# A change to a kernel

A Trainium2 kernel in raw Bass. Each change is traced through the code before it is run; then its result is given, and at the end why.

## The inputs

From the reference program:

~~~python
D_MODEL = 1024
BATCH = 1
SEQ = 512
DEPTH = 1
D_MIX = D_MODEL
MLA_HEADS = 4
MLA_NOPE = 128
MLA_ROPE = 64
MLA_QK = MLA_NOPE + MLA_ROPE
MLA_V = 128
MLA_Q_LORA = 384
MLA_KV_LORA = 256
DIFF_HEADS = 4
DIFF_DQK = 64
DIFF_DV = 2 * DIFF_DQK
IN_MLA = MLA_Q_LORA + MLA_KV_LORA + MLA_ROPE
IN_DIFF_Q = DIFF_HEADS * 2 * DIFF_DQK
IN_DIFF_V = DIFF_HEADS * DIFF_DV
IN_COLS = IN_MLA + 2 * IN_DIFF_Q + IN_DIFF_V
ROPE_THETA = 10000.0
Q_BLOCK = 128
RMS_EPS = 1e-6
PEER_HEADS = 8
PEER_NKEYS = 128
PEER_EXPERTS = PEER_NKEYS * PEER_NKEYS
PEER_DK_HALF = 128
PEER_TOPK = 16
PEER_CHUNK = 128
ADA_INIT = 0.2
DEPTH_2 = 2
N_A_LAYERS = DEPTH_2 // 2
N_B_LAYERS = DEPTH_2 - N_A_LAYERS
EPS = 1e-6
EXPAND = 2
CONV_D = EXPAND * D_MODEL
CONV_WIDTH = 3
N_HEADS = 16
HEAD_DIM = D_MODEL // N_HEADS
N_KV_GROUPS = 4
HEADS_PER_GROUP = N_HEADS // N_KV_GROUPS
ATTN_D = N_HEADS * HEAD_DIM
KV_D = N_KV_GROUPS * HEAD_DIM
N_BRANCH = 3
N_KV_STREAMS = 6
ROT_DIM = HEAD_DIM // 4
CMP_BLOCK = 32
def setup_inputs(seed=0):
    out = dict(first_inputs(seed))
    for name, value in second_inputs(seed + 1).items():
        if name != "x":
            out[name + "_2"] = value
    return out
def setup_inputs(seed=0):
    import zlib
    import numpy as np
    out = dict(_drawn_inputs(seed))
    spreads = {}
    factors = {'norm1_g': 8.0,
     'mla_q_lat_g': 8.0,
     'mla_w_q_up': 3.76,
     'mla_kv_lat_g': 8.0,
     'mla_q_g': 8.0,
     'mla_k_g': 8.0,
     'diff_q_g': 8.0,
     'diff_k_g': 8.0,
     'diff_lq1': 62.761,
     'diff_lk1': 6.235,
     'diff_lq2': 5.731,
     'diff_lk2': 2.947,
     'diff_subln_g': 8.0,
     'norm2_g': 8.0,
     'a_norm_2': 5.342,
     'kv_norm_2': 64.0,
     'cmp_pos_k_2': 58.207,
     'cmp_pos_v_2': 30.624,
     'b_norm_2': 64.0,
     'final_norm_2': 29.814}
    for name, (base, spread) in spreads.items():
        noise = np.random.default_rng([zlib.crc32(name.encode()), seed]).standard_normal(out[name].shape)
        drawn = base * np.exp(spread * noise) if base else spread * noise
        out[name] = __import__('jax').numpy.asarray(drawn.astype(out[name].dtype))
    for name, factor in factors.items():
        out[name] = (out[name] * factor).astype(out[name].dtype)
    return out
~~~

## The kernel

This version passes the check below. Parts that the changes do not touch are left out, as marked.

~~~python
from contextlib import ExitStack
import numpy as np
import concourse.bass as bass
from concourse import mybir
ALU = mybir.AluOpType
ACT = mybir.ActivationFunctionType
F32 = mybir.dt.float32
F32R = mybir.dt.float32r
U32 = mybir.dt.uint32
BF16 = mybir.dt.bfloat16
AX_X = mybir.AxisListType.X
P = 128
S = 512
TB = S // P
D = 1024
DC = D // P
# ... lines 17 to 22 left out
PEER_H, NKEYS, TOPK = 8, 128, 16
HP = PEER_H * 2
HK = PEER_H * TOPK
CONV_D = 2048
CC = CONV_D // P
NSA_H, GROUPS, HD = 16, 4, 64
CMP_BLOCK, CMP_STRIDE, CMP_HID = 32, 16, 256
# ... lines 30 to 36 stand in the diff
SLOT = 1024
SLOTS = 4
AHEAD = 2
GT = 32
EG = 4
# ... lines 42 to 45 left out
DENSE = slice(FETCHED, S)
# ... lines 47 to 50 left out
for _name, _n in (("ada_b", 48), ("norm1", 8), ("norm2", 8), ("a_norm", 8), ("kv_norm", 8),
                  ("b_norm", 8), ("final", 8), ("q_lat", 3), ("kv_lat", 2), ("q_nope", 1), ("q_pe", 1),
# ... lines 53 to 60 left out
for _name, _n in (("ident", P), ("ones", P), ("ones64", P), ("rot64", P), ("rot16", P), ("iota", P),
                  ("mask16", P), ("cos", S), ("sin", S),
                  ("cmp_add", TB * NCP), ("cmp_mul", TB * NCP), ("eps", len(EPS_N))):
# ... lines 64 to 75 left out
    def up(self, name, key=None, by=1):
        self.count[name] = self.count.get(name, 0) + by
        if key is not None:
            assert (name, key) not in self.value, (name, key)
            self.value[name, key] = self.count[name]
        return self.sem(name), by
    def at(self, name, key):
        return self.sem(name), self.known[name, key] if self.known else 0
# ... lines 84 to 95 left out
        before, self.frees[k] = self.frees.get(k, ()), freed
# ... lines 97 to 105 left out
    def wait_ge(self, sem, value):
        if self.seen.get(sem.name, 0) < value:
            self.seen[sem.name] = value
            self.e.wait_ge(sem, value)
# ... lines 110 to 121 left out
HALVES = (slice(0, 64), slice(64, 128))
HEAD_TASKS = [("kn", 0, 3)]
# ... lines 124 to 129 left out
ATTEND_TASKS = [(h, qb, 3 if qb < TB - 1 or h < MLA_H else 6) for h in range(MLA_H + DIFF_H) for qb in range(TB)]
# ... lines 131 to 146 left out
    for tb in range(TB):
# ... lines 148 to 207 left out
def build(nc, ins, out):
    with ExitStack() as ctx:
# ... lines 210 to 228 left out
        arena_r = nc.alloc_sbuf_tensor_at("arena_r", [P, ARENA], F32R, offset=nc.lookup_mloc(arena).addr)
# ... lines 230 to 233 left out
        up, at, now = events.up, events.at, events.now
# ... lines 235 to 242 left out
        ident, ones = const("ident"), const("ones")
# ... lines 244 to 254 left out
        act_hl = [(act_r[:, c, 0, :], act_r[:, c, 1, :]) for c in range(DC)]
        act_dense = [(hi[:, DENSE], lo[:, DENSE]) for hi, lo in act_hl]
        y_tok, h_tok = act_f[:, :, 0, 0:P], act_f[:, :, 1, 0:P]
        def bank_of(key):
            return banks_mem[:, banks.of(key), :]
# ... lines 260 to 263 left out
        PLAN, first = [], {}
# ... lines 265 to 274 left out
        width = [ins[name].shape[2] for name, _ in PLAN]
        def weight(n, c, per=DC):
            size = width[n] // per
            return [weights_r[:, n % (AHEAD + 1), k, c * size:(c + 1) * size] for k in range(2)]
# ... lines 279 to 284 left out
        def three(w, x):
            return [(w[0], x[0]), (w[0], x[1]), (w[1], x[0])]
        pos = [0]
        def view(n, *dims, mem=None):
            a = (arena if mem is None else mem)[:, pos[0]:pos[0] + n]
            pos[0] += n
            assert pos[0] <= ARENA, pos[0]
            if len(dims) == 2:
                return a.rearrange("p (a b) -> p a b", a=dims[0])
            if len(dims) >= 3:
                names = "abcd"[:len(dims)]
                return a.rearrange(f"p ({' '.join(names)}) -> p {' '.join(names)}", **dict(zip(names, dims)))
            return a
# ... lines 298 to 309 left out
        pos[0] = head_end
# ... lines 311 to 316 left out
        pos[0] = lists_at
# ... lines 318 to 322 left out
        pos[0] = 0
# ... lines 324 to 337 left out
        stage_at = pos[0]
        stage_mem = [view(GT * P, P, GT) for _ in range(2)]
        assert pos[0] <= lists_at
        pos[0] = stage_at
        keys = view(HP * P, HP, P)
        query_mem, score_mem = view(2 * S, 2, S), view(3 * S, 3, S)
        pos[0] = 0
        gate_mem = [view(EG * DT, DT // GT, EG, GT) for _ in range(2)]
        coef_mem = view((EG + 2) * 2 * DT, EG + 2, 2, DT, mem=arena_r)
        down_mem = view((EG + 2) * 2 * SLOT, EG + 2, 2, SLOT, mem=arena_r)
        assert pos[0] <= v_at
        pos[0] = v_at
        v_raw = view(2 * SLOT, 2, SLOT)
        conv_y = arena_r[:, 0:2 * CC * S].rearrange("p (s c t) -> p s c t", s=2, c=CC)
        conv_hl = [(conv_y[:, 0, c, :], conv_y[:, 1, c, :]) for c in range(CC)]
        pos[0] = 2 * CC * S
        padded_mem, work_mem = view(2 * (S + 2), 2, S + 2), view(8 * S, 8, S)
        pos[0] = 0
        k_slc, k_win = view(GROUPS * S, GROUPS, S), view(GROUPS * S, GROUPS, S)
        v_sw = view(TB * S, TB, S)
        kcmp = view(GROUPS * NCP, GROUPS, NCP)
        vcmp = view(GROUPS * GROUPS * HD, GROUPS, GROUPS * HD)
        gate_rows = view(TB * 48, TB, 48)
        hidden = view(4 * P, 4, P)
        bias_cols = view(4)
        after_kv = pos[0]
        strm_at = pos[0]
        strm = [[view(GROUPS * STREAM, GROUPS, STREAM, mem=arena_r) for _ in range(2)] for _ in range(2)]
        strm_all = arena_r[:, strm_at:pos[0]].bitcast(F32).rearrange("p (a n) -> p a n", n=STREAM)
# ... lines 367 to 376 stand in the diff
        gates4 = gate_rows.rearrange("p t (h b) -> p t h b", b=3)
        turned2_mem = view(2 * TB * S, 2, TB, S)
        probs2_mem = [*(rope_mem[:, k, :] for k in range(4)), cmp_mem[0][0]]
        pos[0] = 0
        result = view(DC * S, DC, S)
        spans, a = {}, 0
        factors = {}
        for name, n, factor in (("norm1", 8, D ** 0.5), ("norm2", 8, D ** 0.5), ("a_norm", 8, D ** 0.5),
                                ("kv_norm", 8, D ** 0.5), ("b_norm", 8, D ** 0.5), ("final", 8, D ** 0.5),
                                ("q_lat", 3, Q_LORA ** 0.5), ("kv_lat", 2, KV_LORA ** 0.5),
                                ("q_nope", 1, NOPE ** 0.5 * (NOPE + ROPE) ** -0.5),
                                ("q_pe", 1, ROPE ** 0.5 * (NOPE + ROPE) ** -0.5),
                                ("k_nope", 1, NOPE ** 0.5), ("k_pe", 1, ROPE ** 0.5),
                                ("dq", 1, 1.0), ("dk", 1, DIFF_DQK ** 0.5),
# ... lines 391 to 398 stand in the diff
            if kind == "qn":
                return ("q_up", i), QC, ones, NOPE, "q_nope", [(q_nope[:, i, :], slice(0, P))]
            if kind == "qp":
                return ("q_up", MLA_H + i), QC, const("ones64"), ROPE, "q_pe", [(q_pe[:, i, :], slice(0, P))]
            if kind == "kp":
                return None, 2, const("ones64"), ROPE, "k_pe", [(k_pe[HALVES[j], j, :], HALVES[j]) for j in range(2)]
            if kind == "dq":
                return None, 6 + i, const("ones64"), DIFF_DQK, "dq", [(q_diff[:, i, :], slice(0, P))]
            return (None, 10 + i, const("ones64"), DIFF_DQK, "dk",
                    [(k_diff[HALVES[j], 2 * i + j, :], HALVES[j]) for j in range(2)])
        def head_done(kind, i):
            source, n, *_ = head(kind, i)
            return ("head", (kind, i)) if source else ("lin", n)
# ... lines 412 to 430 left out
        def sync_program(e):
# ... lines 432 to 438 left out
            def weights_to(n):
                while loaded[0] < min(n, len(PLAN)):
                    i = loaded[0]
                    name, j = PLAN[i]
                    raw(("w", i), ins[name][j], ("lo", (("w", i), len(pieces(width[i])) - 1)))
                    loaded[0] += 1
# ... lines 445 to 485 left out
            blocks = iter(range(0, NKEYS, EG))
            def gates_next():
                i = next(blocks, None)
                if i is not None:
# ... lines 490 to 493 left out
                    e.dma_start(gate_mem[k].rearrange("p b i t -> p b (i t)"), src).then_inc(*up(f"gates{k}_in", i, 16))
            used = place["peer_u", STASHED[-1]] + 1
            for step in dense_steps():
                if step == ("coef", 0):
                    for n in (DT // GT - 2, DT // GT - 1):
                        w.wait_ge(*at(f"gates{n % 2}_out", n))
# ... lines 500 to 519 left out
            w.wait_ge(*at("res", ("x3", DC - 1)))
            e.dma_start(pe_cols, ins["cmp_pos"]).then_inc(*up("pos_in", 0, 16))
# ... lines 522 to 527 left out
        def tensor_program(e):
            w = Waits(e)
            def bank(key, *freed, hold=False):
                k, before = banks.take(key, *freed, hold=hold)
                for ev in before:
                    w.wait_ge(*at(*ev))
                return banks_mem[:, k, :]
            def split_in(key, n):
                for ev in made(key, n):
                    w.wait_ge(*at(*ev))
            def group(out_, pairs, start=True, stop=True):
                for n, (a, b) in enumerate(pairs):
                    last = e.matmul(out_, a, b, start=start and n == 0, stop=stop and n == len(pairs) - 1)
                return last
            def linear(n, key, acts, act_key, *freed, chunk=0, chunks=1, hold=False):
# ... lines 543 to 549 left out
                last.then_inc(*up("lin", n))
            def begin(n0, keys_, acts, act_key, freed):
                into = [bank(key, *f, hold=key == ("head", "kp", 0)) for key, f in zip(keys_, freed)]
                for c in range(DC):
                    for j, b in enumerate(into):
# ... lines 555 to 557 left out
                        if c == DC - 1:
                            last.then_inc(*up("lin", n0 + j))
            def linear_tokens(n0, n_chunks, key, act_key, freed):
                into = [bank((key, tb), freed(tb)) for tb in range(TB)]
                for s in range(n_chunks):
# ... lines 563 to 565 left out
                    for tb, b in enumerate(into):
                        rows = slice(tb * P, (tb + 1) * P)
# ... lines 568 to 570 left out
                    last.then_inc(*up("lin", n0 + s))
# ... lines 572 to 583 left out
            e.matmul(bank("lam", ("lam_copy", 0))[:, 0:2], ones, lam[:, 0:2], start=True, stop=True).then_inc(*up("lam_sum", 0))
# ... lines 585 to 590 left out
            for t, s in skew([x[2] for x in HEAD_TASKS]):
                kind, i, _ = HEAD_TASKS[t]
# ... lines 593 to 598 left out
                source, n, ones_, _, _, _ = head(kind, i)
                if s == 0 and source:
# ... lines 601 to 605 left out
                    group(b, [(wt[:, c, :], lats[of][c]) for c in range(n)]).then_inc(*up("head", (kind, i)))
# ... lines 607 to 621 left out
            for tb in range(TB):
                b = bank(("v_mla", tb), ("v_copy", ("mla", tb)))
                group(b, [(lats["kv"][c][:, tb * P:(tb + 1) * P], wv[:, c, :]) for c in range(KVC)]).then_inc(
# ... lines 625 to 643 left out
            for t, s in skew([x[2] for x in ATTEND_TASKS]):
                h, qb, _ = ATTEND_TASKS[t]
# ... lines 646 to 689 left out
            for step in gate_steps():
# ... lines 691 to 699 left out
                elif step[0] == "key" and step[2] == 1:
# ... lines 701 to 704 left out
                    for tb in range(TB):
                        rows = slice(tb * P, (tb + 1) * P)
# ... lines 707 to 726 left out
            for step in dense_steps():
# ... lines 728 to 737 left out
                elif step[0] == "down":
                    i0, c = step[1:]
                    b = bank(("down", i0, c), ("res", ("down", i0, c)))[:, 0:DT]
                    for i in range(i0, i0 + EG):
# ... lines 742 to 745 left out
                        last = group(b, three(halves, coef), start=i == i0, stop=i == i0 + EG - 1)
# ... lines 747 to 753 left out
            begin(n0, [("conv", 0, k) for k in range(3)], act_hl, "x2", [[x] for x in conv_freed[:3]])
            for n in range(CC):
                for k, (name, _) in enumerate(conv_freed):
                    if n or k == 3:
                        linear(n0 + n * 4 + k, ("conv", n, k), act_hl, "x2", (name, n))
            project_back("x3", first["a_w_out"], 2, conv_hl, "conv")
            n0 = first["w_kvc"]
            freed = [[("strm_lo", n)] for n in range(2 * GROUPS)]
            begin(n0, [("strm", n) for n in range(3)], act_hl, "x3", freed[:3])
            for n in range(3, 2 * GROUPS):
                linear(n0 + n, ("strm", n), act_hl, "x3", *freed[n])
            for t, s in skew([3] * 4):
                if s == 0:
                    linear(first["w_kvs"] + t, ("raw_key", t), act_hl, "x3", ("key_copy", t))
                elif s == 1:
                    w.wait_ge(*at("key_copy", t))
                    w.wait_ge(*at("consts_in", 0))
# ... lines 771 to 790 stand in the diff
            group(b[:, 0:P], [(w2[:, hc, 0:P], hidden[:, hc, :]) for hc in range(2)]).then_inc(*up("cmp_out", 0))
            b = bank("vcmp", ("vcmp", GROUPS * GROUPS - 1))
            w.wait_ge(*at("hidden_v", 0))
            for g in range(GROUPS):
                for hc in range(2):
                    last = e.matmul(b[:, g * HD:(g + 1) * HD], hidden_v[:, hc * GROUPS + g, :], w2[:, hc, P:P + HD],
# ... lines 797 to 813 stand in the diff
                if s == 0:
                    b = bank(("cscores", qb), ("c_added", qb))
                    for c in range(DC):
                        for j in range(2):
                            g = 2 * (c // 4) + j
                            n = g * 4 + c % 4
                            last = e.matmul(b[:, n * NCP:(n + 1) * NCP], q_raw[:, c, qb * P:(qb + 1) * P],
                                            kcmp[:, g, :], start=True, stop=True)
                    last.then_inc(*up("c_scored", qb))
                else:
                    b = bank(("cturn", qb), ("pc_copy", qb))
                    w.wait_ge(*at("c_probs", qb))
                    p = cmp_mem[cmp_ring.of(qb)][0].rearrange("p (h n) -> p h n", n=NCP)
                    for g in range(GROUPS):
                        last = e.transpose(b[:, g * P:(g + 1) * P],
                                           p[:, 4 * g:4 * g + 4, :].rearrange("p h n -> p (h n)"), ident)
# ... lines 830 to 834 left out
            for t, s in skew([nsa_depth(*x) for x in NSA_TASKS]):
# ... lines 836 to 863 left out
                elif s == 3:
# ... lines 865 to 869 left out
                    last.then_inc(*up("lin", n))
                    banks.give(("nsa", c))
            project_back("x4", first["b_w_out"], 1, act_hl, "y")
        def vector_program(e):
# ... lines 874 to 878 left out
            def low_half(key, src, halves, freed=(), shift=None):
                for p, piece in enumerate(pieces(src.shape[1])):
                    hi, lo = (x[:, piece] for x in halves)
                    w.wait_ge(*at("hi", (key, p)))
# ... lines 883 to 888 left out
                    last.then_inc(*up("lo", (key, p)))
            def weights_to(n):
                while lowered[0] < min(n, len(PLAN)):
                    i = lowered[0]
                    low_half(("w", i), raw_tile(("w", i), width[i]), halves_of(i))
                    lowered[0] += 1
# ... lines 895 to 904 left out
            def normalise(key, gain, shift, r, r_key, beside=lambda c: None):
                for c, s in skew([2] * DC):
                    if s == 0:
                        k, before = wholes.take((key, c), ("lo", ((key, c), 0)))
                        w.wait_ge(*at("rstd", r_key))
                        for ev in before:
                            w.wait_ge(*at(*ev))
                        scaled(whole_mem[:, k, :], res[:, c, :], gain[:, c:c + 1], r).then_inc(*up("normed", (key, c)))
                        beside(c)
                    else:
                        low_half((key, c), whole_mem[:, wholes.of((key, c)), :], act_hl[c],
                                 shift=None if shift is None else shift[:, c:c + 1])
# ... lines 917 to 933 left out
            for name, (n, f) in factors.items():
                e.tensor_scalar(spans[name], col(name, 0, n), f, None, ALU.mult).then_inc(*up("gains"))
# ... lines 936 to 1017 left out
            for t, s in skew([x[2] for x in ATTEND_TASKS]):
                h, qb, _ = ATTEND_TASKS[t]
# ... lines 1020 to 1047 left out
                elif s == 5:
                    head_norm(("sub", h), bank_of(("mixed", h)), P, spans["subln"], whole_mem[:, h % 2, :],
                              ("lo", (("mix", h - 2), 0))).then_inc(*up("mix_norm", h))
                    low_half(("mix", h), whole_mem[:, h % 2, :], act_hl[h])
            def project_back(key, n0, per, gate, columns=()):
                if per == 1:
                    weights_to(n0 + AHEAD + 1)
                for n in range(DC):
# ... lines 1056 to 1058 left out
                    w.wait_ge(*at("lin", n0 + n * per + per - 1))
# ... lines 1060 to 1094 left out
            def fetched(kind, s):
# ... lines 1096 to 1101 left out
                row = fetch_mem[k].rearrange("p (c n) -> p c n", c=DC)
# ... lines 1103 to 1116 left out
            for st_ in gate_steps():
# ... lines 1118 to 1142 left out
                elif st_[0] == "pick" and st_[2] == 0:
# ... lines 1144 to 1149 left out
                    e.tensor_tensor(gij[:, 0, :].rearrange("p (h k) -> p h k", h=PEER_H), fv,
                                    fv[:, :, 0:1].broadcast_to([P, PEER_H, TOPK]), ALU.subtract).then_inc(*up("g_shift", tb))
# ... lines 1152 to 1201 left out
            for n in (DT // GT - 2, DT // GT - 1):
                w.wait_ge(*at(f"gates{n % 2}_out", n))
            used = place["peer_u", STASHED[-1]] + 1
            work = fetched_work()
            for st_ in dense_steps():
# ... lines 1207 to 1213 left out
                elif st_[0] == "coef":
# ... lines 1215 to 1223 left out
                    w.wait_ge(*at(f"gates{gk}_in", i0))
# ... lines 1225 to 1253 left out
            for n in range(CC):
# ... lines 1255 to 1262 left out
                w.wait_ge(*at("lin", n0 + n * 4 + 1))
# ... lines 1264 to 1267 left out
                ak, before = acc_ring.take(n, ("lo", (("conv", n), 0)))
# ... lines 1269 to 1277 left out
                w.wait_ge(*at("lin", n0 + n * 4 + 2))
# ... lines 1279 to 1282 left out
            project_back("x3", first["a_w_out"], 2, None)
            w.wait_ge(*now("res"))
            r3 = refine("x3", D)
            normalise("x3", spans["kv_norm"], None, r3, "x3")
            n0 = first["w_kvc"]
            weights_to(n0 + AHEAD + 1)
            w.wait_ge(*at("zeroed", ("kv", 13)))
            for n in range(2 * GROUPS):
                if n >= 3:
                    weights_to(n0 + n + AHEAD + 1)
                hi, lo = (x[:, n % GROUPS, :] for x in strm[n // GROUPS])
                w.wait_ge(*at("strm_hi", n))
                for rows, skip in ((HALVES[0], 0), (HALVES[1], 1)):
                    last = e.tensor_tensor(lo[rows, 0:S - skip], bank_of(("strm", n))[rows, skip:S],
                                           hi[rows, 0:S - skip].bitcast(F32), ALU.subtract)
                last.then_inc(*up("strm_lo", n))
            w.wait_ge(*at("tables_in", 0))
            for t, s in skew([3] * 4):
                if s == 0:
                    weights_to(first["w_kvs"] + t + AHEAD + 1)
                elif s == 2:
                    dst, m = (k_slc, k_win)[t // 2], t % 2
                    roped(("k16", t), [(dst[HALVES[j], 2 * m + j, :], HALVES[j]) for j in range(2)],
# ... lines 1306 to 1322 stand in the diff
                e.tensor_copy(kcmp[HALVES[g % 2], g, :],
                              bank_of("kcmp")[HALVES[g % 2], g * NCP:(g + 1) * NCP]).then_inc(*up("kcmp", g))
            w.wait_ge(*at("hidden", (1, 1)))
            e.tensor_copy(
                hidden_v.rearrange("p a (i n) -> p a i n", i=GROUPS),
                hidden[:, 2:4, :].rearrange("p c (g n) -> p (c g) n", g=GROUPS).unsqueeze(2).broadcast_to(
                    [P, 2 * GROUPS, GROUPS, NCP])).then_inc(*up("hidden_v", 0))
            w.wait_ge(*at("cmp_out", 1))
            for g in range(GROUPS):
                for i in range(GROUPS):
                    rows = slice(i * NCP, (i + 1) * NCP)
                    e.tensor_copy(vcmp[rows, g, i * HD:(i + 1) * HD],
                                  bank_of("vcmp")[rows, g * HD:(g + 1) * HD]).then_inc(*up("vcmp", g * GROUPS + i))
# ... lines 1336 to 1341 stand in the diff
                if s == 0:
                    ck, before = cmp_ring.take(qb, ("c_turned", qb))
                    mem, st = cmp_mem[ck]
                    p = mem.rearrange("p (h n) -> p h n", n=NCP)
                    add = const("cmp_add")[:, qb * NCP:(qb + 1) * NCP].unsqueeze(1).broadcast_to(wide)
# ... lines 1347 to 1349 left out
                    e.tensor_tensor(p, bank_of(("cscores", qb)).rearrange("p (h n) -> p h n", n=NCP), add,
# ... lines 1351 to 1353 left out
                    e.tensor_tensor(p, p, st[:, 0:NSA_H].unsqueeze(2).broadcast_to(wide),
                                    ALU.subtract).then_inc(*up("c_shift", qb))
                else:
                    mem, st = cmp_mem[cmp_ring.of(qb)]
                    p, sm = mem.rearrange("p (h n) -> p h n", n=NCP), st[:, NSA_H:2 * NSA_H]
                    mul = const("cmp_mul")[:, qb * NCP:(qb + 1) * NCP].unsqueeze(1).broadcast_to(wide)
# ... lines 1360 to 1396 left out
            for c in range(DC):
                scaled(result[:, c, :], res[:, c, :], spans["final"][:, c:c + 1], r).then_inc(*up("normed", ("final", c)))
        def scalar_program(e):
            w = Waits(e)
            rounded = [0]
            def high_half(key, src, hi, ready, freed=(), shift=None):
                for p, piece in enumerate(pieces(src.shape[1])):
                    w.wait_ge(*ready)
# ... lines 1405 to 1410 left out
                    last.then_inc(*up("hi", (key, p)))
            def weights_to(n):
                while rounded[0] < min(n, len(PLAN)):
                    i = rounded[0]
                    key = ("w", i)
                    high_half(key, raw_tile(key, width[i]), halves_of(i)[0], raw_in(key),
                              [("lin", i - AHEAD - 1)] if i > AHEAD else [])
                    rounded[0] += 1
# ... lines 1419 to 1423 left out
            def rough(key, last, n, *freed):
# ... lines 1425 to 1428 left out
                e.activation(rstd_mem[:, k, :], bank_of(("ssq", key)), ACT.Abs_reciprocal_sqrt,
                             bias=eps_col(n)).then_inc(*up("rough", key))
                w.wait_ge(*at("rough", key))
                e.activation(newton_mem[:, k, :], rstd_mem[:, k, :], ACT.Square).then_inc(*up("squared_root", key))
            def normalise(key, shift, freed=(), beside=lambda c: None):
                for c in range(DC):
                    beside(c)
                    high_half((key, c), whole_mem[:, wholes.of((key, c)), :], act_hl[c][0], at("normed", (key, c)), freed,
                              None if shift is None else shift[:, c:c + 1])
            def copy(event, key, dst, src, *ready):
                for ev in ready:
                    w.wait_ge(*at(*ev))
                e.activation(dst, src, ACT.Copy).then_inc(*up(event, key))
# ... lines 1442 to 1448 left out
            e.activation(ident_r[:, :], ident, ACT.Copy).then_inc(*up("ident_r", 0))
# ... lines 1450 to 1465 left out
            for t, s in skew([x[2] for x in HEAD_TASKS]):
                kind, i, _ = HEAD_TASKS[t]
# ... lines 1468 to 1500 left out
            for t, s in skew([x[2] for x in ATTEND_TASKS]):
                h, qb, _ = ATTEND_TASKS[t]
# ... lines 1503 to 1534 left out
            def finish_stash():
# ... lines 1536 to 1540 left out
                w.wait_ge(*at("lin", place["peer_u", i]))
# ... lines 1542 to 1600 left out
            for n in (DT // GT - 2, DT // GT - 1):
                w.wait_ge(*at(f"gates{n % 2}_out", n))
# ... lines 1603 to 1614 left out
            for st_ in dense_steps():
# ... lines 1616 to 1623 left out
                elif st_[0] == "coef":
                    i = st_[1]
                    if i not in STASHED:
                        k, before = up_ring.take(i, ("lo", (("coef", i), 0)))
                        w.wait_ge(*at("lin", place["peer_u", i]))
# ... lines 1629 to 1644 left out
            normalise("x2", None)
            n0 = first["a_w_in"]
            for n in range(CC):
# ... lines 1648 to 1653 left out
                copy("c_copy", n, work_mem[:, k, :], bank_of(("conv", n, 0)), ("lin", n0 + n * 4), *before)
                k, before = conv_z_ring.take(n, ("conv_z", n))
                w.wait_ge(*at("lin", n0 + n * 4 + 3))
# ... lines 1657 to 1662 left out
            project_back("x3", first["a_w_out"], 2)
            rough("x3", DC - 1, D, ("normed", ("x3b", DC - 1)))
            normalise("x3", None)
            n0 = first["w_kvc"]
            weights_to(n0 + AHEAD + 1)
            w.wait_ge(*at("zeroed", ("kv", 13)))
            for n in range(2 * GROUPS):
                if n >= 3:
                    weights_to(n0 + n + AHEAD + 1)
                hi = strm[n // GROUPS][0][:, n % GROUPS, :]
                w.wait_ge(*at("lin", n0 + n))
                for rows, skip in ((HALVES[0], 0), (HALVES[1], 1)):
                    last = e.activation(hi[rows, 0:S - skip], bank_of(("strm", n))[rows, skip:S], ACT.Copy)
                last.then_inc(*up("strm_hi", n))
            for t, s in skew([3] * 4):
                if s == 0:
                    weights_to(first["w_kvs"] + t + AHEAD + 1)
                    k, before = raw_key_ring.take(t, ("roped", ("k16", t)))
                    copy("key_copy", t, raw_key_mem[:, k, :], bank_of(("raw_key", t)), ("lin", first["w_kvs"] + t),
                         *before)
            for n in range(4):
# ... lines 1684 to 1704 stand in the diff
                w.wait_ge(*at("lin", first["b_q"] + c))
                e.activation(q_raw[:, c, :], bank_of(("q_raw", c)), ACT.Copy, scale=HD ** -0.5).then_inc(*up("q2_copy", c))
            for qb, s in skew([2] * TB):
                if s == 0:
                    p = cmp_mem[cmp_ring.of(qb)][0].rearrange("p (h n) -> p h n", n=NCP)
                    w.wait_ge(*at("c_shift", qb))
                    e.activation(p, p, ACT.Exp).then_inc(*up("c_exp", qb))
                else:
                    copy("pc_copy", qb, pc_t[:, :, qb * P:(qb + 1) * P],
                         bank_of(("cturn", qb)).rearrange("p (g q) -> p g q", g=GROUPS), ("c_turned", qb))
            for t, s in skew([nsa_depth(*x) for x in NSA_TASKS]):
# ... lines 1716 to 1723 left out
                elif s == 3:
                    weights_to(first["b_z"] + c + AHEAD + 1)
                    k, before = z_ring.take(c, ("gated_z", c))
                    w.wait_ge(*at("lin", first["b_z"] + c))
                    for ev in before:
                        w.wait_ge(*at(*ev))
                    e.activation(z_mem[:, k, :], bank_of(("z", c)), ACT.Silu).then_inc(*up("z_silu", c))
# ... lines 1731 to 1734 left out
        def gpsimd_program(e):
            w = Waits(e)
            def cosines(key, x, ring, mem, ready):
                k, before = ring.take(key, ("roped", key))
                w.wait_ge(*at(*ready))
# ... lines 1740 to 1742 left out
                e.tensor_tensor(mem(k), x, const("cos"), ALU.mult).then_inc(*up("cosines", key))
            def zeroed(key, tiles):
                for n, t in enumerate(tiles):
# ... lines 1746 to 1748 left out
            zeroed("heads", [k_pe[HALVES[1 - h], h, :] for h in range(2)]
                   + [k_diff[HALVES[1 - h % 2], h, :] for h in range(8)])
            w.wait_ge(*at("consts_in", 0))
            for t, s in skew([x[2] for x in HEAD_TASKS]):
                kind, i, _ = HEAD_TASKS[t]
# ... lines 1754 to 1766 left out
            for n in range(CC):
                acc = work_mem[:, 6 + acc_ring.of(n), :]
                w.wait_ge(*at("conv_b", n))
                w.wait_ge(*at("z_copy", n))
                w.wait_ge(*now("conv_z"))
                e.tensor_tensor(acc, acc, work_mem[:, 3 + conv_z_ring.of(n), :], ALU.mult).then_inc(*up("conv_z", n))
            w.wait_ge(*at("res", ("x3", DC - 1)))
            zeroed("kv", [t[HALVES[1 - g % 2], g, :] for g in range(GROUPS) for t in (k_slc, k_win, kcmp)]
                   + [vcmp, strm_all[:, :, S - 1:STREAM]])
            w.wait_ge(*at("tables_in", 0))
            for t, s in skew([3] * 4):
                if s == 1:
                    cosines(("k16", t), raw_key_mem[:, raw_key_ring.of(t), :], cos16_ring, lambda k: cos16_mem[:, k, :],
                            ("key_copy", t))
            w.wait_ge(*at("c_scored", TB - 1))
            for c, s in skew([2] * DC):
                if s == 0:
# ... lines 1784 to 1790 left out
        with nc.Block() as block:
            @block.sync
            def _(e):
                sync_program(e)
            @block.tensor
            def _(e):
                tensor_program(e)
            @block.vector
            def _(e):
                vector_program(e)
            @block.scalar
            def _(e):
                scalar_program(e)
            @block.gpsimd
            def _(e):
# ... lines 1806 to 1813 left out
def make_consts():
# ... lines 1815 to 1826 left out
    pos = np.arange(S, dtype=np.float32)
# ... lines 1828 to 1851 left out
def lay_out(a):
# ... lines 1853 to 1874 left out
    for name, one, two in (("lam_q", "diff_lq1", "diff_lq2"), ("lam_k", "diff_lk1", "diff_lk2")):
# ... lines 1876 to 1895 left out
    w1 = [g[n].reshape(CMP_PAIRS // 4, 4, P, CMP_HID).transpose(0, 2, 1, 3).reshape(4, P, -1)
          for n in ("cmp_w1_k_2", "cmp_w1_v_2")]
    pos = [g[n].reshape(CMP_PAIRS, P).T for n in ("cmp_pos_k_2", "cmp_pos_v_2")]
# ... lines 1899 to 1901 left out
    return {
# ... lines 1903 to 1917 left out
        "peer_v": g["peer_v"][0].reshape(NKEYS, P, D),
        "peer_u_rows": g["peer_u"][0],
        "a_w_in": a_w_in,
        "a_w_out": w_out,
# ... lines 1922 to 1928 stand in the diff
        "b_q": chunked(bq),
        "b_z": chunked(bz),
        "b_w_out": chunked(bo),
    }
def kernel(**inputs):
# ... lines 1934 to 1937 left out
    ins = {k[3:]: nc.dram_tensor(k, list(v.shape), F32, kind="ExternalInput").ap() for k, v in arrays.items()}
# ... lines 1939 to 1942 left out
~~~

## The check

Each version is built for the chip and then run in the instruction-level simulator with its race detector on. The run must end, and the outputs must be finite and agree with the reference within bounds. A version can fail by a data race, a semaphore race, a deadlock, NaN or inf, wrong values, a read of memory that it has not written, or a refusal by the build. The simulator fills memory that was never written with NaN and refuses most reads of bytes that still belong to an earlier tile. The race detector takes semaphore waits and drains, with what follows from them, as order. Queue order serves between TensorE's matmuls and transposes, except in the row-tile case below; on another engine it does not order a compute instruction's write after an earlier compute instruction's read, whatever the distance. It also counts as data races, when nothing orders them, two engines on one PSUM bank and 32-partition quadrant, reads included; two matmuls from different row tiles of one tiling mode into one bank and quadrant; and two Pool instructions in which different Q7 cores both read or both write the same 16 partitions, the cores being counted from each operand's start partition. A wait on an engine's compute instruction covers its earlier compute instructions. Most reads of SBUF or PSUM bytes last written under another tensor's name are refused, padding included.

## Change 1, to the kernel above

~~~diff
--- before.py
+++ after.py
@@ -30,7 +30,7 @@
 NCMP = S // CMP_STRIDE - 1
 NCP = NCMP + 1
 CMP_PAIRS = CMP_BLOCK // 2
-STREAM = S + CMP_BLOCK + CMP_STRIDE
+STREAM = S + CMP_STRIDE
 SLC_BLOCK, N_SELECT, WINDOW = 64, 16, 512
 assert S // SLC_BLOCK <= N_SELECT and WINDOW >= S
 ARENA = 23552
@@ -367,10 +367,12 @@
         pe_cols = view(32)
         w2 = view(4 * P, 2, 2 * P)
         hidden_v = view(2 * GROUPS * P, 2 * GROUPS, P)
+        cmp_rows = view(2 * CMP_HID, 2, CMP_HID)
         raw_key_mem, cos16_mem, sin16_mem = view(3 * S, 3, S), view(2 * S, 2, S), view(2 * S, 2, S)
         pos[0] = after_kv
         q_raw = view(DC * S, DC, S)
         z_mem = view(2 * S, 2, S)
+        gate_cols = z_mem[:, 1, :]
         rope_mem = root_mem[:, :, :]
         pc_t = view(GROUPS * S, GROUPS, S)
         cmp_mem = [(view(NSA_H * NCP), view(2 * NSA_H)) for _ in range(2)]
@@ -391,8 +393,12 @@
                                 ("subln", 1, P ** 0.5 * (1.0 - LAMBDA_INIT))):
             spans[name], factors[name] = gains[:, a:a + n], (n, -0.5 * factor)
             a += n
-        def cmp_done(which):
-            return "lin", first["cmp_w1"] + which * 4 + 3
+        def cmp_tile(m):
+            return m // 2 % 2, 2 * (1 - m // 4) + m % 2
+        def pos_at(which, late):
+            a = S if late else S - CMP_STRIDE
+            return ([x[:, 0, a:a + CMP_STRIDE:2] for x in strm[which]],
+                    pe_cols[:, which * 16 + 8 * late:which * 16 + 8 * late + 8])
         def head(kind, i):
             if kind == "kn":
                 return ("kv_up", i), KVC, ones, NOPE, "k_nope", [(k_nope[:, i, :], slice(0, P))]
@@ -771,20 +777,24 @@
                     rope(("k16", t), raw_key_mem[:, raw_key_ring.of(t), :], const("rot16"), ("rope_read", ("k16", t)))
             linear_tokens(first["w_vsw"], 4, "v_sw", "x3", lambda tb: ("v_copy", ("sw", tb)))
             w.wait_ge(*at("strm_lo", 2 * GROUPS - 1))
+            into = [bank(("cmp", which), ("cmp_copy", which))[:, 0:CMP_HID] for which in range(2)]
+            for m in range(8):
+                which, i = cmp_tile(m)
+                n = first["cmp_w1"] + m
+                split_in(("w", n), width[n])
+                w.wait_ge(*at("pos_lo", (which, i // 2)))
+                for l in range(4):
+                    a = 2 * (4 * i + l)
+                    blocks = [x[:, :, a:a + CMP_STRIDE * (NCP - 1) + 1:CMP_STRIDE] for x in strm[which]]
+                    last = group(into[which], three(blocks, weight(n, l, 4)), start=(m // 4, m % 2, l) == (0, 0, 0),
+                                 stop=(m // 4, m % 2, l) == (1, 1, 3))
+                last.then_inc(*up("lin", n))
             for which in range(2):
-                w.wait_ge(*at("pos_lo", which))
-                into = [bank(("hidden", which, hc), ("hidden", (which, hc)))[:, 0:GROUPS * (NCP + 2)].rearrange(
-                    "p (g n) -> p g n", g=GROUPS) for hc in range(2)]
-                for i in range(4):
-                    n = first["cmp_w1"] + which * 4 + i
-                    split_in(("w", n), width[n])
-                    for l in range(4):
-                        a = 2 * (4 * i + l)
-                        blocks = [x[:, :, a:a + CMP_STRIDE * (NCP + 1) + 1:CMP_STRIDE] for x in strm[which]]
-                        for hc, b in enumerate(into):
-                            last = group(b, three([x[:, hc * P:(hc + 1) * P] for x in weight(n, l, 4)], blocks),
-                                         start=(i, l) == (0, 0), stop=(i, l) == (3, 3))
-                    last.then_inc(*up("lin", n))
+                b = bank(("hidden", which), ("hidden", (which, 1)))
+                w.wait_ge(*at("cmp_copy", which))
+                for hc in range(2):
+                    last = e.transpose(b[:, hc * P:(hc + 1) * P], cmp_rows[:, which, hc * P:(hc + 1) * P], ident)
+                last.then_inc(*up("cmp_turned", which))
             b = bank("kcmp", ("kcmp", GROUPS - 1))
             w.wait_ge(*at("hidden", (1, 1)))
             w.wait_ge(*at("w2_in", 0))
@@ -797,17 +807,21 @@
                                     start=hc == 0, stop=hc == 1)
             last.then_inc(*up("cmp_out", 1))
             n = first["w_gates"]
-            b = bank("gates", ("gate_rows", 0))
+            b = bank("gates", ("gate_cols", 0))[0:48, :]
             split_in(("w", n), width[n])
             for c in range(DC):
                 split_in(("x3b", c), S)
-            for tb in range(TB):
-                rows = slice(tb * P, (tb + 1) * P)
-                last = group(b[:, tb * 48:(tb + 1) * 48],
-                             [x for c in range(DC) for x in three([y[:, rows] for y in act_hl[c]], weight(n, c))])
+                last = group(b, three(weight(n, c), act_hl[c]), start=c == 0, stop=c == DC - 1)
             last.then_inc(*up("lin", n))
             for c in range(DC):
                 linear(first["b_q"] + c, ("q_raw", c), act_hl, "x3b", ("q2_copy", c))
+                if c == 0:
+                    b = bank("gate_rows", ("gate_rows", 0))
+                    w.wait_ge(*at("gate_cols", 0))
+                    for tb in range(TB):
+                        last = e.transpose(b[:, tb * 48:(tb + 1) * 48], gate_cols[0:48, tb * P:(tb + 1) * P],
+                                           ident[0:48, 0:48])
+                    last.then_inc(*up("gates_turned", 0))
             w.wait_ge(*at("q2_copy", DC - 1))
             w.wait_ge(*at("kcmp", GROUPS - 1))
             for qb, s in skew([2] * TB):
@@ -1306,17 +1320,23 @@
                           lambda k: cos16_mem[:, k, :], lambda k: sin16_mem[:, k, :], cos16_ring, sin16_ring)
             for n in range(4):
                 weights_to(first["w_vsw"] + n + AHEAD + 1)
+            def pos_low(which, late):
+                (hi, lo), added = pos_at(which, late)
+                w.wait_ge(*at("pos_hi", (which, late)))
+                e.tensor_tensor(lo, added, hi.bitcast(F32), ALU.subtract).then_inc(*up("pos_lo", (which, late)))
+            def beside(c):
+                weights_to(first["cmp_w1"] + c + AHEAD + 1)
+                if c in (2, 4):
+                    pos_low(c // 2 - 1, 0)
             for which in range(2):
-                w.wait_ge(*at("pos_hi", which))
-                hi, lo = (x[:, 0, S:S + CMP_BLOCK:2] for x in strm[which])
-                e.tensor_tensor(lo, pe_cols[:, which * 16:which * 16 + 16], hi.bitcast(F32),
-                                ALU.subtract).then_inc(*up("pos_lo", which))
-            normalise("x3b", spans["b_norm"], None, r3, "x3", lambda c: weights_to(first["cmp_w1"] + c + AHEAD + 1))
+                pos_low(which, 1)
+            normalise("x3b", spans["b_norm"], None, r3, "x3", beside)
             for which in range(2):
+                w.wait_ge(*at("cmp_turned", which))
                 for hc in range(2):
-                    w.wait_ge(*at(*cmp_done(which)))
                     slot = which * 2 + hc
-                    e.tensor_copy(bias_cols[:, slot:slot + 1], bank_of(("hidden", which, hc))[:, NCP:NCP + 1]).then_inc(
+                    at_ = hc * P + NCP - 1
+                    e.tensor_copy(bias_cols[:, slot:slot + 1], bank_of(("hidden", which))[:, at_:at_ + 1]).then_inc(
                         *up("bias_copy", (which, hc)))
             w.wait_ge(*at("cmp_out", 0))
             for g in range(GROUPS):
@@ -1336,6 +1356,10 @@
             weights_to(first["b_q"] + AHEAD)
             for c in range(DC):
                 weights_to(first["b_q"] + c + AHEAD + 1)
+                if c == 2:
+                    w.wait_ge(*at("gates_turned", 0))
+                    e.tensor_copy(gate_rows.rearrange("p a b -> p (a b)"), bank_of("gate_rows")[:, 0:TB * 48]).then_inc(
+                        *up("gate_rows", 0))
             wide = [P, NSA_H, NCP]
             w.wait_ge(*at("gate_rows", 0))
             for qb, s in skew([2] * TB):
@@ -1684,21 +1708,28 @@
                 weights_to(first["w_vsw"] + n + AHEAD + 1)
             for tb in range(TB):
                 copy("v_copy", ("sw", tb), v_sw[:, tb, :], bank_of(("v_sw", tb)), ("lin", first["w_vsw"] + 3))
+            def pos_high(which, late, *ready):
+                (hi, _), added = pos_at(which, late)
+                copy("pos_hi", (which, late), hi, added, ("pos_in", 0), *ready)
+            def beside(c):
+                weights_to(first["cmp_w1"] + c + AHEAD + 1)
+                if c in (2, 4):
+                    pos_high(c // 2 - 1, 0, ("lin", first["cmp_w1"] + c - 1))
             for which in range(2):
-                copy("pos_hi", which, strm[which][0][:, 0, S:S + CMP_BLOCK:2], pe_cols[:, which * 16:which * 16 + 16], ("pos_in", 0))
-            normalise("x3b", None, [("lin", first["cmp_w1"] - 1)], lambda c: weights_to(first["cmp_w1"] + c + AHEAD + 1))
+                pos_high(which, 1)
+            normalise("x3b", None, [("lin", first["cmp_w1"] - 1)], beside)
+            for which in range(2):
+                copy("cmp_copy", which, cmp_rows[:, which, :], bank_of(("cmp", which))[:, 0:CMP_HID],
+                     ("lin", first["cmp_w1"] + 5 + 2 * which))
             for which in range(2):
                 for hc in range(2):
                     slot = which * 2 + hc
                     w.wait_ge(*at("bias_copy", (which, hc)))
-                    e.activation(hidden[:, slot, :].rearrange("p (g n) -> p g n", g=GROUPS),
-                                 bank_of(("hidden", which, hc))[:, 0:GROUPS * (NCP + 2)].rearrange(
-                                     "p (g n) -> p g n", g=GROUPS)[:, :, 0:NCP], ACT.Gelu_apprx_tanh,
-                                 bias=bias_cols[:, slot:slot + 1]).then_inc(*up("hidden", (which, hc)))
+                    e.activation(hidden[:, slot, :], bank_of(("hidden", which))[:, hc * P:(hc + 1) * P],
+                                 ACT.Gelu_apprx_tanh, bias=bias_cols[:, slot:slot + 1]).then_inc(*up("hidden", (which, hc)))
             weights_to(first["b_q"] + AHEAD)
             w.wait_ge(*at("lin", first["w_gates"]))
-            e.activation(gate_rows.rearrange("p a b -> p (a b)"), bank_of("gates")[:, 0:TB * 48],
-                         ACT.Sigmoid).then_inc(*up("gate_rows", 0))
+            e.activation(gate_cols[0:48, :], bank_of("gates")[0:48, :], ACT.Sigmoid).then_inc(*up("gate_cols", 0))
             w.wait_ge(*at("vcmp", GROUPS * GROUPS - 1))
             for c in range(DC):
                 weights_to(first["b_q"] + c + AHEAD + 1)
@@ -1922,7 +1953,7 @@
         "w_kvc": chunked(kc),
         "w_kvs": chunked(ks),
         "w_vsw": moving(vsw, 2),
-        "cmp_w1": np.concatenate(w1),
+        "cmp_w1": np.concatenate([w1[which][2 * late:2 * late + 2] for late in (1, 0) for which in range(2)]),
         "cmp_pos": np.concatenate(pos, axis=1),
         "cmp_w2": np.concatenate([w2k, w2k, w2v, w2v], axis=2).reshape(P, -1),
         "w_gates": moving(bw[:, D:D + 48], DC),
~~~

### Trace

1. Hunks in order.
 - `STREAM` goes from 560 to 528 columns.
 - `cmp_rows` (512 columns) is added, and `gate_cols` aliases slot 1 of `z_mem`.
 - `cmp_done` goes. `cmp_tile` and `pos_at` set the new tile order and the place of the position columns.
 - Tensor: cmp_w1 products now have `blocks` stationary and weights moving, into banks `("cmp", which)`. Transposes then fill `("hidden", which)`, one bank per `which` where there was one per `(which, hc)`.
 - Tensor: gates are computed as [48, 512] and then transposed after b_q 0.
 - Vector: `pos_low` in two phases, `bias_copy` from the shared hidden bank, and a copy to `gate_rows` at c == 2.
 - Scalar: `pos_high` in two phases, `cmp_copy`, gelu from the shared bank, sigmoid to `gate_cols`.
 - Host: cmp_w1 tiles are reordered late first.

2. Stream bounds. The last slice has a = 30: `a:a + 16*31 + 1:16` is 30:527:16, which gives 32 elements ending at 526, under 528. The late position columns are 512:528:2, 8 elements, and the early ones 496:512:2, 8 elements. `pe_cols` offsets are `which*16 + 8*late`. Late a = 16..30 at n = 31 reads 512..526, and early a = 0..14 reads 496..510. Both map to the right pair, so group 0 column 31 holds the bias.

3. Does the early position write destroy tokens 496..511 before use? `cmp_tile` gives m = 0,1 → (0,2),(0,3); 2,3 → (1,2),(1,3); 4,5 → (0,0),(0,1); 6,7 → (1,0),(1,1). Tokens 496..511 of block 30 are read by late tiles only. Early tiles at n = 30 read 480..494. The host concatenation `for late in (1, 0) for which in range(2)` yields the same order. Scalar waits `("lin", cmp_w1 + c - 1)`: m = 1 for which 0 and m = 3 for which 1, the last late tiles. The Trainium skill's TensorE page says matmuls complete in program order, so that wait covers them. `pos_low` waits `pos_hi` and inherits the order. Closed.

4. Could the two phases deadlock? Tensor m = 0..3 need `pos_lo` (0,1) and (1,1), made before `normalise`. Scalar at c = 2 already needs lin cmp_w1+1 to round weight cmp_w1+4. Vector at c = 2 has issued `normed` for chunk 2 before `beside(2)` waits on `pos_hi` (0,0), and scalar reaches that after chunk 1 only. At c = 4 scalar waits for m = 3, which needs weight cmp_w1+3, rounded earlier. m = 4 needs (0,0) and m = 6 needs (1,0), both supplied. At c = 7 weight cmp_w1+9 needs lin cmp_w1+6, reachable once (1,0) is done. No cycle.

5. Accumulation. `start` is true at m = 0 and m = 2 with l = 0, first pair only; `stop` falls at m = 5 and m = 7, l = 3. The two groups sit in separate banks, so neither clears the other's bits. Each stationary block is 4 × 32 = 128 columns and each weight slice 1024 / 4 = 256 columns, so the output is [128, 256] fp32, 1 KiB of a bank. `cmp_copy` waits cmp_w1 + 5 and + 7. Legal by the printed rules; how the builder treats a stationary operand with two free dimensions is not shown.

6. Arena. `strm` takes 4 × 2112 = 8448 columns where it took 8960, and `cmp_rows` takes back 512, so later tiles keep their offsets. After `after_kv`: `q_raw` 0..4096, `z_mem` 4096..5120, with `gate_cols` at 4608..5120. `cmp_rows` starts at 8448 + 32 + 512 + 1024 = 10016, clear of `gate_cols`. The strm bytes under `gate_cols` are last read by m = 7, and scalar waits on lin w_gates, later on TensorE. Closed.

7. Gates. `weight(n, c)` is [128, 48] stationary with `act_hl[c]` moving [128, 512], giving [48, 512]. Sigmoid writes rows 0:48, and the transposes read only those rows with `ident[0:48, 0:48]`. Output columns `tb*48` match the `gate_rows` layout. Vector waits `gates_turned` at c = 2. Its weights there need lin b_q+1 at most, issued after the gate transposes and seven takes before any ordinary reuse of that bank. The allocator's code is left out. The later silu write to `z_mem` slot 1 waits on a b_z linear, issued after those transposes. Closed.

8. The hidden banks. Tensor writes `b[:, hc*P:(hc+1)*P]` for both hc in the one bank `("hidden", which)`, then increments `cmp_turned`. Vector, for which = 0, waits `cmp_turned` and issues two copies:
 - hc = 0: reads `[:, 31:32]`, `bias_copy` becomes 1;
 - hc = 1: reads `[:, 159:160]`, `bias_copy` becomes 2.
Scalar, for (0,0), waits `at("bias_copy", (0, 0))`, value 1, then `e.activation(hidden[:, slot, :], bank_of(("hidden", which))[:, hc * P:(hc + 1) * P]`.
Does anything hold that gelu until Vector's second read is done? The wait value 1 covers only the first copy. Scalar's preceding waits are the `cmp_copy` lin waits and weight waits, all prior to `cmp_turned`. Vector's hc = 1 copy waits for nothing from scalar. So ScalarE reads columns 0..127 while VectorE may read column 159 of the same bank, over all 128 partitions and so all four quadrants.

9. Does it matter that both are reads, of different columns? The Trainium skill's PSUM page states that ScalarE and VectorE on one bank and quadrant at once raise a collision, reads against reads and disjoint columns included. The check counts this too. Before the change, hc = 0 and hc = 1 had different banks, so waiting on one `bias_copy` was enough. For which = 1 the same pair recurs: value 3 releases the (1,0) gelu while the copy reaching 4 is unordered. The (which, 1) gelus wait for 2 and 4, and are clean.

10. Remaining places. The `cmp` banks are read by scalar alone. `kcmp` and `vcmp` banks are read by Vector alone, after `cmp_out`. The hidden bank is freed at `("hidden", (which, 1))`, whose gelu waited on both bias copies, so its reuse is ordered.

11. Weighing. The token/position reuse, deadlock, arena and gate paths close. The unordered pair in step 8 exists on every schedule as a missing order, and the race detector is expected to report it when the first gelu meets the second bias copy. A builder refusal of the strided stationary operand is only a remote possibility. Forecast: a PSUM bank conflict between ScalarE and VectorE on `("hidden", 0)`.

Verdict before the run: it fails with a data race (chance of passing: 4 in 100).

### Result

The version was refused by the build.

~~~text
AssertionError: matmul: the stationary operand (lhsT) lowers to [[23552, 128], [528, 4], [16, 32]], which must be a [K, M] pattern with exactly one free dimension (got 3 dims including the partition dim); slice or rearrange lhsT so its free dims merge (the compiler back end: "RHS AP can only have one free dimension")
  line 1826, in build: @block.tensor
  line 1828, in _: tensor_program(e)
  line 789, in tensor_program: last = group(into[which], three(blocks, weight(n, l, 4)), start=(m // 4, m % 2, l) == (0, 0, 0),
  line 546, in group: last = e.matmul(out_, a, b, start=start and n == 0, stop=stop and n == len(pairs) - 1)
~~~

## Trying a fix

The build refuses lhsT at the first `group` over `into[which]`. `[528, 4], [16, 32]` is `x[:, :, a:a + CMP_STRIDE * (NCP - 1) + 1:CMP_STRIDE]`: four groups `STREAM` = 528 apart, 32 blocks 16 apart. They merge only if the group step is 32 * 16 = 512. The change moved `blocks` from moving to stationary operand, a form step 5 left open. A repair must pack the groups at 512 and put the late position columns behind group 3, making one [16, 128] pattern. The early ones go to group 3's tokens 496..511, so the bias is stationary column 127. Four 32-column matmuls would also build one free dimension, but rest on column tiles for float32r. The collision of steps 8 and 9 lies behind this refusal; each gelu must wait for both bias copies.

~~~diff
--- before.py
+++ after.py
@@ -31,5 +31,5 @@
 NCP = NCMP + 1
 CMP_PAIRS = CMP_BLOCK // 2
-STREAM = S + CMP_STRIDE
+STREAM = GROUPS * (S + CMP_STRIDE)
 SLC_BLOCK, N_SELECT, WINDOW = 64, 16, 512
 assert S // SLC_BLOCK <= N_SELECT and WINDOW >= S
@@ -363,5 +363,6 @@
         after_kv = pos[0]
         strm_at = pos[0]
-        strm = [[view(GROUPS * STREAM, GROUPS, STREAM, mem=arena_r) for _ in range(2)] for _ in range(2)]
+        strm_flat = [[view(STREAM, mem=arena_r) for _ in range(2)] for _ in range(2)]
+        strm = [[x[:, 0:GROUPS * S].rearrange("p (g t) -> p g t", g=GROUPS) for x in pair] for pair in strm_flat]
         strm_all = arena_r[:, strm_at:pos[0]].bitcast(F32).rearrange("p (a n) -> p a n", n=STREAM)
         pe_cols = view(32)
@@ -397,6 +398,6 @@
             return m // 2 % 2, 2 * (1 - m // 4) + m % 2
         def pos_at(which, late):
-            a = S if late else S - CMP_STRIDE
-            return ([x[:, 0, a:a + CMP_STRIDE:2] for x in strm[which]],
+            a = GROUPS * S if late else GROUPS * S - CMP_STRIDE
+            return ([x[:, a:a + CMP_STRIDE:2] for x in strm_flat[which]],
                     pe_cols[:, which * 16 + 8 * late:which * 16 + 8 * late + 8])
         def head(kind, i):
@@ -786,5 +787,5 @@
                 for l in range(4):
                     a = 2 * (4 * i + l)
-                    blocks = [x[:, :, a:a + CMP_STRIDE * (NCP - 1) + 1:CMP_STRIDE] for x in strm[which]]
+                    blocks = [x[:, a:a + CMP_STRIDE * (P - 1) + 1:CMP_STRIDE] for x in strm_flat[which]]
                     last = group(into[which], three(blocks, weight(n, l, 4)), start=(m // 4, m % 2, l) == (0, 0, 0),
                                  stop=(m // 4, m % 2, l) == (1, 1, 3))
@@ -1336,5 +1337,5 @@
                 for hc in range(2):
                     slot = which * 2 + hc
-                    at_ = hc * P + NCP - 1
+                    at_ = hc * P + P - 1
                     e.tensor_copy(bias_cols[:, slot:slot + 1], bank_of(("hidden", which))[:, at_:at_ + 1]).then_inc(
                         *up("bias_copy", (which, hc)))
@@ -1725,5 +1726,5 @@
                 for hc in range(2):
                     slot = which * 2 + hc
-                    w.wait_ge(*at("bias_copy", (which, hc)))
+                    w.wait_ge(*at("bias_copy", (which, 1)))
                     e.activation(hidden[:, slot, :], bank_of(("hidden", which))[:, hc * P:(hc + 1) * P],
                                  ACT.Gelu_apprx_tanh, bias=bias_cols[:, slot:slot + 1]).then_inc(*up("hidden", (which, hc)))
@@ -1804,5 +1805,5 @@
             w.wait_ge(*at("res", ("x3", DC - 1)))
             zeroed("kv", [t[HALVES[1 - g % 2], g, :] for g in range(GROUPS) for t in (k_slc, k_win, kcmp)]
-                   + [vcmp, strm_all[:, :, S - 1:STREAM]])
+                   + [vcmp, strm_all[:, :, GROUPS * S - 1:STREAM]])
             w.wait_ge(*at("tables_in", 0))
             for t, s in skew([3] * 4):
~~~

The flat slice has 128 columns at step 16 and ends at 30 + 2032 = 2062, inside 2112. Four views still take 8448 columns, so no offset moves. Late tiles read group 3's tokens 496..510 before the early positions replace them. Column 31 of groups 0..2 now mixes two groups' tokens; it is finite and likely masked. Both bias copies precede either gelu. Left-out uses of the stream and the first run of the gate transposes are the remaining risks. Chance of passing: 77 in 100.

The patched version passed the check.

The run confirms the flat `[16, 128]` operand and the whole patched program; it was not run on a chip. The patch cures the refusal and orders the collision behind it. Neither was tested alone. "A repair must pack the groups at 512" is too strong: 512 is the only group step that merges with 32 blocks 16 apart, but another layout, or one matmul for each group, can also give one free dimension. That column 31 is "likely masked" guesses at left-out lines. The first gelu of each hidden bank gives up its overlap with the second bias copy.

## Why change 1 failed

The deciding rule comes from the build: a stationary operand takes one free dimension. Before the change the blocks were moving, and lhsT was the contiguous slice `x[:, hc * P:(hc + 1) * P]`. The second fault has the rule of step 9: reads by ScalarE and VectorE of one bank and quadrant need an order. A separate bank for each `hc` had protected them.

On a chip. The build refuses this version, so no program exists and nothing reaches a chip.

The trace in hindsight. Step 5 went wrong. It took 4 × 32 = 128 columns as enough and wrote "Legal by the printed rules", though it left open how the builder treats two free dimensions. Step 11 then called a refusal "only a remote possibility" and forecast that the race detector would report the bank conflict, and the verdict of a data race followed it. The printed slice and `STREAM` were enough to see that the two dimensions cannot merge, and the diff shows `blocks` passing from the moving to the stationary side.

Steps 8 and 9 hold: they found a second fault, which the build stopped short of, so that race was never reported by a run. The patched version waits on `("bias_copy", (which, 1))` and passes.

Step 7 rested "seven takes before any ordinary reuse" on an allocator whose code it said was left out, so that count was unsupported.

To carry over. When a matmul's operands swap sides, write the new stationary operand as step and count pairs, and check that the free dimensions merge into one (outer step = inner step × inner count), not merely that the product is 128.
